# Per-layer split of the FFN down-projection between the seven-product scheme and plain products

A Trainium2 kernel in Tile, reviewed for correctness before it was run.

## The reference

~~~python
import math
import jax, jax.numpy as jnp
from jax import lax
import numpy as np
D_MODEL = 1024
BATCH = 1
SEQ = 256
DEPTH = 2
N_MIXERS = 2
N_HEADS = 16
HEAD_DIM = D_MODEL // N_HEADS
FOX_Q_BLOCK = 128
MOBA_BLOCK = 256
MOBA_TOP_K = 3
MOBA_Q_CHUNK = 32
REL_BUCKETS = 32
REL_MAX_DIST = 128
D_FF = ((8 * D_MODEL // 3 + 255) // 256) * 256
PLE_DIM = 256
RMS_EPS = 1e-6
N_FOX = (DEPTH + 1) // 2
N_MOBA = DEPTH // 2
kernel_name = "hybrid_fox_moba_t5bias_swiglu_ple"
def _rmsnorm(x, g):
    x32 = x.astype(jnp.float32)
    y = x32 * lax.rsqrt(jnp.mean(x32 * x32, axis=-1, keepdims=True) + RMS_EPS)
    return (y * g.astype(jnp.float32)).astype(x.dtype)
def _heads(t):
    b, s, _ = t.shape
    return t.reshape(b, s, N_HEADS, HEAD_DIM).transpose(0, 2, 1, 3)
def _merge_heads(o):
    b, h, s, d = o.shape
    return o.transpose(0, 2, 1, 3).reshape(b, s, h * d)
def _t5_bucket(rel):
    n = jnp.maximum(rel, 0)
    max_exact = REL_BUCKETS // 2
    nf = jnp.maximum(n, 1).astype(jnp.float32)
    large = max_exact + (jnp.log(nf / max_exact) / math.log(REL_MAX_DIST / max_exact)
                         * (REL_BUCKETS - max_exact)).astype(jnp.int32)
    large = jnp.minimum(large, REL_BUCKETS - 1)
    return jnp.where(n < max_exact, n, large)
def _fox_attention(q, k, v, log_f):
    b, h, s, d = q.shape
    nb = s // FOX_Q_BLOCK
    scale = HEAD_DIM ** -0.5
    c = jnp.cumsum(log_f, axis=-1)
    qb = q.reshape(b, h, nb, FOX_Q_BLOCK, d).transpose(2, 0, 1, 3, 4)
    cqb = c.reshape(b, h, nb, FOX_Q_BLOCK).transpose(2, 0, 1, 3)
    key_pos = jnp.arange(s)
    def block(args):
        qblk, cq, j = args
        t = j * FOX_Q_BLOCK + jnp.arange(FOX_Q_BLOCK)
        logits = jnp.einsum('bhqd,bhkd->bhqk', qblk, k).astype(jnp.float32) * scale
        logits = logits + cq[..., None] - c[:, :, None, :]
        logits = jnp.where(key_pos[None, :] <= t[:, None], logits, -jnp.inf)
        probs = jax.nn.softmax(logits, axis=-1).astype(v.dtype)
        return jnp.einsum('bhqk,bhkd->bhqd', probs, v)
    out = lax.map(block, (qb, cqb, jnp.arange(nb)))
    return out.transpose(1, 2, 0, 3, 4).reshape(b, h, s, d)
def _moba_attention(q, k, v, rel_table):
    b, h, s, d = q.shape
    scale = HEAD_DIM ** -0.5
    nblk = -(-s // MOBA_BLOCK)
    pad = nblk * MOBA_BLOCK - s
    kp = jnp.pad(k, ((0, 0), (0, 0), (0, pad), (0, 0)))
    vp = jnp.pad(v, ((0, 0), (0, 0), (0, pad), (0, 0)))
    kb = kp.reshape(b, h, nblk, MOBA_BLOCK, d)
    vb = vp.reshape(b, h, nblk, MOBA_BLOCK, d)
    kmean = jnp.mean(kb.astype(jnp.float32), axis=3).astype(q.dtype)
    n_sel = min(MOBA_TOP_K, nblk)
    n_chunks = s // MOBA_Q_CHUNK
    qc = q.reshape(b, h, n_chunks, MOBA_Q_CHUNK, d).transpose(2, 0, 1, 3, 4)
    table_ht = rel_table.T.astype(jnp.float32)
    bi = jnp.arange(b)[:, None, None, None]
    hi = jnp.arange(h)[None, :, None, None]
    hi5 = jnp.arange(h)[None, :, None, None, None]
    blk_ids = jnp.arange(nblk)
    in_blk = jnp.arange(MOBA_BLOCK)
    def chunk(args):
        qblk, ci = args
        t = ci * MOBA_Q_CHUNK + jnp.arange(MOBA_Q_CHUNK)
        own = (ci * MOBA_Q_CHUNK) // MOBA_BLOCK
        gate = jnp.einsum('bhqd,bhnd->bhqn', qblk, kmean).astype(jnp.float32)
        gate = jnp.where(blk_ids < own, gate, -jnp.inf)
        _, idx = lax.top_k(gate, n_sel)
        sel_valid = idx < own
        kg = kb[bi, hi, idx]
        vg = vb[bi, hi, idx]
        s_g = jnp.einsum('bhqd,bhqnkd->bhqnk', qblk, kg).astype(jnp.float32) * scale
        pos_g = idx[..., None] * MOBA_BLOCK + in_blk
        rel_g = t[None, None, :, None, None] - pos_g
        s_g = s_g + table_ht[hi5, _t5_bucket(rel_g)]
        s_g = jnp.where(sel_valid[..., None], s_g, -jnp.inf)
        ko = lax.dynamic_slice_in_dim(kp, own * MOBA_BLOCK, MOBA_BLOCK, axis=2)
        vo = lax.dynamic_slice_in_dim(vp, own * MOBA_BLOCK, MOBA_BLOCK, axis=2)
        s_o = jnp.einsum('bhqd,bhkd->bhqk', qblk, ko).astype(jnp.float32) * scale
        rel_o = t[:, None] - (own * MOBA_BLOCK + in_blk)[None, :]
        s_o = s_o + table_ht[:, _t5_bucket(rel_o)][None]
        s_o = jnp.where(rel_o >= 0, s_o, -jnp.inf)
        logits = jnp.concatenate(
            [s_g.reshape(b, h, MOBA_Q_CHUNK, n_sel * MOBA_BLOCK), s_o], axis=-1)
        probs = jax.nn.softmax(logits, axis=-1).astype(v.dtype)
        p_g = probs[..., :n_sel * MOBA_BLOCK].reshape(b, h, MOBA_Q_CHUNK, n_sel, MOBA_BLOCK)
        p_o = probs[..., n_sel * MOBA_BLOCK:]
        return (jnp.einsum('bhqnk,bhqnkd->bhqd', p_g, vg)
                + jnp.einsum('bhqk,bhkd->bhqd', p_o, vo))
    out = lax.map(chunk, (qc, jnp.arange(n_chunks)))
    return out.transpose(1, 2, 0, 3, 4).reshape(b, h, s, d)
def setup_inputs(seed: int = 0) -> dict:
    key = jax.random.key(seed)
    ks = jax.random.split(key, 20)
    f32 = jnp.float32
    D, H = D_MODEL, N_HEADS
    res_scale = (2.0 * DEPTH) ** -0.5
    def nrm(k, shape, scale):
        return jax.random.normal(k, shape, f32) * scale
    return {
        "x": nrm(ks[0], (BATCH, SEQ, D), 1.0),
        "p": nrm(ks[1], (DEPTH, BATCH, SEQ, PLE_DIM), 1.0),
        "attn_norm_g": 1.0 + nrm(ks[2], (DEPTH, D), 0.02),
        "fox_w_in": nrm(ks[3], (N_FOX, D, 3 * D + H), D ** -0.5),
        "fox_b_f": 2.0 + nrm(ks[4], (N_FOX, H), 0.5),
        "fox_w_o": nrm(ks[5], (N_FOX, D, D), D ** -0.5 * res_scale),
        "moba_w_in": nrm(ks[6], (N_MOBA, D, 3 * D), D ** -0.5),
        "moba_w_o": nrm(ks[7], (N_MOBA, D, D), D ** -0.5 * res_scale),
        "rel_bias_table": nrm(ks[8], (REL_BUCKETS, H), 0.5),
        "ffn_norm_g": 1.0 + nrm(ks[9], (DEPTH, D), 0.02),
        "ffn_w_in": nrm(ks[10], (DEPTH, D, 2 * D_FF), D ** -0.5),
        "ffn_w_out": nrm(ks[11], (DEPTH, D_FF, D), D_FF ** -0.5 * res_scale),
        "ple_norm_g": 1.0 + nrm(ks[12], (DEPTH, D), 0.02),
        "ple_w_gate": nrm(ks[13], (DEPTH, D, D), D ** -0.5),
        "ple_w_up": nrm(ks[14], (DEPTH, PLE_DIM, D), PLE_DIM ** -0.5 * res_scale),
        "final_norm_g": 1.0 + nrm(ks[15], (D,), 0.02),
    }
def reference(x, p, attn_norm_g, fox_w_in, fox_b_f, fox_w_o, moba_w_in, moba_w_o, rel_bias_table,
              ffn_norm_g, ffn_w_in, ffn_w_out, ple_norm_g, ple_w_gate, ple_w_up, final_norm_g):
    D = D_MODEL
    h = x
    for i in range(DEPTH):
        u = _rmsnorm(h, attn_norm_g[i])
        j = i // N_MIXERS
        if i % N_MIXERS == 0:
            proj = u @ fox_w_in[j]
            q, k, v = _heads(proj[..., :D]), _heads(proj[..., D:2 * D]), _heads(proj[..., 2 * D:3 * D])
            f_logit = proj[..., 3 * D:].astype(jnp.float32) + fox_b_f[j].astype(jnp.float32)
            log_f = jax.nn.log_sigmoid(f_logit).transpose(0, 2, 1)
            o = _fox_attention(q, k, v, log_f)
            h = h + _merge_heads(o) @ fox_w_o[j]
        else:
            proj = u @ moba_w_in[j]
            q, k, v = _heads(proj[..., :D]), _heads(proj[..., D:2 * D]), _heads(proj[..., 2 * D:])
            o = _moba_attention(q, k, v, rel_bias_table)
            h = h + _merge_heads(o) @ moba_w_o[j]
        u = _rmsnorm(h, ffn_norm_g[i])
        gu = u @ ffn_w_in[i]
        h = h + (jax.nn.silu(gu[..., :D_FF]) * gu[..., D_FF:]) @ ffn_w_out[i]
        gate = jax.nn.sigmoid(_rmsnorm(h, ple_norm_g[i]) @ ple_w_gate[i])
        h = h + gate * (p[i] @ ple_w_up[i])
    return _rmsnorm(h, final_norm_g)
_drawn_inputs = setup_inputs
def setup_inputs(seed=0):
    import zlib
    import numpy as np
    out = dict(_drawn_inputs(seed))
    spreads = {}
    factors = {'attn_norm_g': 7.763, 'ffn_norm_g': 5.152, 'ple_norm_g': 8.0, 'final_norm_g': 2.865}
    for name, (base, spread) in spreads.items():
        noise = np.random.default_rng([zlib.crc32(name.encode()), seed]).standard_normal(out[name].shape)
        drawn = base * np.exp(spread * noise) if base else spread * noise
        out[name] = __import__('jax').numpy.asarray(drawn.astype(out[name].dtype))
    for name, factor in factors.items():
        out[name] = (out[name] * factor).astype(out[name].dtype)
    return out
~~~

## The kernel before

This version passed the check below.

Parts that the change does not touch are left out, as marked.

~~~python
import math
from contextlib import ExitStack, nullcontext
import numpy as np
import concourse.bass as bass
import concourse.tile as tile
from concourse import mybir
from concourse._compat import with_exitstack
F32 = mybir.dt.float32
F32R = mybir.dt.float32r
AF = mybir.ActivationFunctionType
ALU = mybir.AluOpType
P = 128
S = 256
D = 1024
KT = D // P
H = 16
DH = 64
NP = H // 2
DFF = 2816
FT = DFF // P
SEVEN = FT - 6
DP = 256
EPS = 1e-6
BUCKETS = 32
MAX_DIST = 128
BIG = 1e30
HW = 1024
HC = 512
GC = 32
NCHUNK = 54
UP = 4 * NCHUNK - 13
WARM = 9
GN = 64
CST = 528
EARLY = 4
VISITS = (((), (), ()), ((), (0, 1, 2), ()), ((0, 1, 2), (3, 4), (0, 1, 2)), ((3, 4), (5, 6, 7), (3, 4)))
XK = ((0, 1, 0), (1, 2, 2), (2, 3, 3), (3, 4, 4), (4, 8, 4))
def x_size(c):
    return P * ((XK[c][1] - XK[c][0]) * S + (0 if c else GN))
def x_at(c):
    return XK[c][2] * P * HW + sum(x_size(i) for i in range(c))
def w_at(i):
    return i * P * HW + sum(x_size(c) for c in range(len(XK)) if XK[c][2] <= i)
RAW = 6
RVW = 384
LINE = 64
APART = 16
FAR, NEAR = 48, 104
ENTRY = 2
FURTHER = 8
_LO2, _BOTH1_BACK, _BOTH1, _BOTH2, _HI1, _LO1 = ((0, 0), (2, 8), 0), ((1, -8), (1, -8), 0), ((1, 8), (1, 8), 0), \
    ((2, 8), (2, 8), 0), ((1, 8), (0, 0), 0), ((0, 0), (1, 8), 0)
_BOTH2_BACK, _LO1_BACK, _HI1_BACK, _HI2, _LO2_FAR = ((2, -8), (2, -8), 0), ((0, 0), (1, -8), 0), ((1, -8), (0, 0), 0), \
    ((2, 8), (0, 0), 0), ((0, 0), (2, 8), 64)
FORMS = {(_l, 0, _j): _HI2 for _l in range(2) for _j in (0, 4, 6)}
FORMS.update({(_l, "wo", _n): _HI2 for _l in range(2) for _n in (0, 4)})
@with_exitstack
def trunk(ctx: ExitStack, tc: tile.TileContext, pt, w, cst, gf, out):
    nc = tc.nc
    one = ctx.enter_context(tc.tile_pool(name="one", bufs=1))
    work = ctx.enter_context(tc.tile_pool(name="work", bufs=2))
    tiny = ctx.enter_context(tc.tile_pool(name="tiny", bufs=2))
    ps = ctx.enter_context(tc.tile_pool(name="ps", bufs=8, space=bass.MemoryType.PSUM))
    dram = ctx.enter_context(tc.tile_pool(name="dram", bufs=1, space=bass.MemoryType.DRAM))
    def bank(name):
        return ps.tile([P, 512], F32, tag="bank", name=name)
    def f32(ap):
        return ap.bitcast(F32)
    mm = nc.tensor.matmul
    def mm3(o, a, b, start, stop):
        (ah, al), (bh, bl) = a, b
        mm(o, ah, bh, start=start, stop=False, skip_group_check=True)
        mm(o, ah, bl, start=False, stop=False, skip_group_check=True)
        return mm(o, al, bh, start=False, stop=stop, skip_group_check=True).ins
    first_line = one.tile([P, 32], F32, name="first_line")
    ones = first_line[:, 0:1]
    nc.gpsimd.memset(ones, 1.0)
    warm = first_line[:, 8:9]
    def table(func, after=None):
        nc.scalar.activation(warm, ones if after is None else after, func)
    def packed(a, at, n):
        return bass.AP(tensor=a.tensor, offset=a.offset + at, ap=[[n, P], [1, n]])
    gx = one.tile([P, GN + KT * S + GN], F32, name="gx")
    gn = gx[:, 0:7 * KT].rearrange("p (n k) -> p n k", k=KT)
    hx = gx[:, GN:GN + KT * S].rearrange("p (k s) -> p k s", s=S)
    def x_blocks(c):
# ... lines 87 to 94 left out
    for _ in range(WARM):
        mm(cold, still.to_broadcast([P, P]), still.to_broadcast([P, 512]), start=True, stop=True)
    fg = work.tile([P, KT, GC], F32, tag="e", bufs=6, name="fg")
    nc.gpsimd.memset(fg, 0.0)
    cs = one.tile([P, CST], F32, name="cs")
# ... lines 100 to 103 left out
    def half(at=0, entry=0, form=None, after=0):
        i = state["next"]
        state["next"] += 1
        raw = work.tile([P, HW], F32, tag="raw", bufs=RAW, name=f"raw{i}")
        ht = work.tile([P, HW + 2 * LINE], F32R, tag="whi", bufs=6, name=f"whi{i}")
        hi = ht[:, at:at + HW]
        lt = work.tile([P, HW + 2 * LINE], F32R, tag="wlo", bufs=6, name=f"wlo{i}")
# ... lines 111 to 140 left out
        for q in range(parts):
            c = slice(q * HW // parts, (q + 1) * HW // parts)
            nc.sync.dma_start(raw[:, c], packed(w, w_at(i) + q * P * HC, HW // parts))
            if q == 0 and i < EARLY:
                first_blocks(i)
            nc.scalar.activation(hi[:, c], raw[:, c], AF.Copy)
            nc.vector.tensor_tensor(lo[:, c], raw[:, c], f32(hi[:, c]), op=ALU.subtract)
        return hi, lo
    def sevenfold():
        i = state["next"]
        state["next"] += 1
        raw, more = [work.tile([P, 4, S], F32, tag="raw", bufs=RAW, name=f"{n}{i}") for n in ("raw", "sums")]
# ... lines 153 to 157 left out
        for q, (src, ats) in enumerate(((raw[:, 1:4], (FAR, 0)), (more, (FAR, FAR)))):
            n = src.shape[1]
            ts = [work.tile([P, HW + 2 * LINE], F32R, tag=f"w{x}", bufs=6, name=f"w{x}{i}_{q}") for x in ("hi", "lo")]
# ... lines 161 to 170 left out
    class Norm:
        def __init__(self, n):
            self.n = n
            self.both = work.tile([P, KT, 2, S], F32R, tag="act", name=f"g{n}")
# ... lines 175 to 186 left out
        def square(self, hf):
            for m in (4 * hf, 4 * hf + 2):
                src = hx[:, m:m + 2].rearrange("p m s -> p (m s)")
                if m == 0:
                    self.ss = work.tile([P, HC], F32, tag="ss", bufs=1, name=f"ss{self.n}")
                    nc.scalar.activation(self.ss, src, AF.Square)
                    continue
                sq = work.tile([P, HC], F32, tag="t2k", bufs=3, name=f"sq{self.n}_{m}")
                nc.scalar.activation(sq, src, AF.Square)
                nc.vector.tensor_tensor(self.ss, self.ss, sq, op=ALU.add)
            if hf:
                nc.vector.tensor_tensor(self.ss[:, 0:S], self.ss[:, 0:S], self.ss[:, S:2 * S], op=ALU.add)
                if self.n < 5:
                    self.sh = work.tile([P, S], F32R, tag="t2k", bufs=3, name=f"sh{self.n}")
                    half_ = work.tile([P // 2, S], F32, tag="sg", name=f"low{self.n}")
# ... lines 202 to 207 left out
        def by_rows(self, pr):
            n = self.n
            mm(pr[:, 0:S], every, self.sh, start=True, stop=True, skip_group_check=True)
            ry = work.tile([P, 2, S], F32, tag="t2k", bufs=3, name=f"ry{n}")
            y, a = ry[:, 0], ry[:, 1]
            self.y = y[:, 0:1]
            self.row = work.tile([P, 2, S], F32, tag="row", name=f"row{n}")
# ... lines 215 to 222 left out
            self.col = tiny.tile([P, 2], F32, tag="col", name=f"col{n}")
# ... lines 224 to 245 left out
    nhalf = tiny.tile([P, 2], F32, bufs=1, name="nhalf")
    nc.gpsimd.memset(nhalf, -0.5)
    zero = work.tile([H, S], F32, tag="pt", bufs=6, name="zero")
    nc.gpsimd.memset(zero, 0.0)
    vf = one.tile([P, 2, D], F32, name="vf")
    every = one.tile([P, 2 * P], F32R, name="every")
# ... lines 252 to 256 left out
    def tokens(o, x, t, w, start, stop):
        at = slice(t * P, (t + 1) * P)
        return mm3(o, (x[0][:, at], x[1][:, at]), w, start, stop)
    def pair_unit(bks, c, wt, x, ts=(0, 1), mid=None):
        for kk in range(2):
            k = 2 * c + kk
            if kk and mid:
                mid()
            for t in ts:
                tokens(bks[t], x(k), t, [w[:, kk * HC:(kk + 1) * HC] for w in wt], k == 0, k == KT - 1)
    def feature_unit(bks, wt, off, x, start, stop):
        hi, lo = wt
        for m in range(4):
            o = bks[m // 2][:, (m % 2) * S:(m % 2 + 1) * S]
            mm3(o, (hi[off + m], lo[off + m]), x, start and m % 2 == 0, stop)
    def residual(hf, bks):
        for b in range(2):
# ... lines 274 to 276 left out
    def fox_bias(nm):
# ... lines 278 to 280 left out
        for k in range(KT - groups, -1, -groups):
            for g in range(groups):
                mm(pf[GC * g:GC * g + GC, :S], fg[:, k + g], hx[:, k + g], start=(k == KT - groups), stop=(k == 0),
                   skip_group_check=True)
        parts = [work.tile([H, S], F32, tag="pt", bufs=6, name=f"fparts{g}") for g in range(1, groups)]
        with tc.issue_after(nm.cast):
# ... lines 287 to 290 left out
        def rest():
            with tc.high_priority():
                f = work.tile([H, S], F32, tag="pt", bufs=6, name="f")
                nc.vector.tensor_tensor(f, parts[0], nm.row[:H, 1], op=ALU.mult)
                nc.vector.tensor_scalar(f, f, bfs, None, op0=ALU.add)
                a = work.tile([H, S], F32, tag="pt", bufs=6, name="fabs")
# ... lines 297 to 300 left out
                cum = work.tile([H, S], F32, tag="pt", bufs=6, name="cum")
                nc.vector.tensor_tensor_scan(cum, f, zero, 0.0, ALU.add, ALU.add)
                cd = dram.tile([H, S], F32, name="cd")
                nc.scalar.dma_start(cd, cum)
            both = work.tile([P, H * 3 * P], F32, tag="bias", bufs=1, name="bias0")
# ... lines 306 to 309 left out
            def masked(js):
                if js:
# ... lines 312 to 314 left out
                    nc.vector.tensor_tensor(c[:, h, P:S], c[:, h, P:S], masks, op=ALU.add)
            return (lambda i: (first[:, i], c[:, i])), masked
        return rest
    rv = work.tile([H, RVW], F32, tag="e", bufs=6, name="rv")
# ... lines 319 to 325 left out
    def moba_bias():
        d1 = dram.tile([H, RVW], F32, name="d1")
        nc.sync.dma_start(d1, rv)
        d2 = [dram.tile([P, 4, RVW], F32, name=f"d2_{g}") for g in range(4)]
# ... lines 330 to 333 left out
        def load(g):
            if g == 0:
                bias.append(work.tile([P, H, 2 * P], F32, tag="bias", bufs=1, name="bias1"))
# ... lines 337 to 342 left out
    def attention(layer, nm, mid, early, nf):
        vb = [bank(f"v{layer}_{b}") for b in range(4)]
        for c in range(4):
            wt = [early.pop(0) if early else half() for _ in range(2)]
            for kk in range(2):
                hi, lo = wt[kk]
                k = 2 * c + kk
                if layer == 1 and k == 3:
                    nm.turn(1)
                    nm.square(1)
                units = [(t, hf) for hf in range(2) for t in range(2)]
                if layer == 0 and k < 3:
                    for part, n in ((part, n) for part in (units[0:2], units[2:4]) for n in range(3)):
                        x, wt_ = ((nm.hi, hi), (nm.lo, hi), (nm.hi, lo))[n]
                        for t, hf in part:
                            mm(vb[2 * t + hf], x[:, k, t * P:(t + 1) * P], wt_[:, hf * HC:(hf + 1) * HC],
                               start=(k == 0 and n == 0), stop=False, skip_group_check=True)
                else:
                    for t, hf in units:
                        if layer == 0 and k == 5 and (t, hf) == units[0]:
                            rest = mid(nm)
                        if layer == 0 and k == 5 and (t, hf) == units[2]:
                            nm.root()
                            table(AF.Exp, nm.y)
                        if layer == 0 and k == 6 and (t, hf) == units[2]:
                            bias, masked = rest()
                        cols = slice(hf * HC, (hf + 1) * HC)
                        tokens(vb[2 * t + hf], nm.k(k), t, (hi[:, cols], lo[:, cols]), k == 0, k == KT - 1)
                if layer == 0 and k == 3:
                    nm.square(0)
                    nm.square(1)
                if layer == 0 and k == 5:
                    distances()
            if layer == 1:
                moba[1](c)
            if layer == 1 and c == 1:
                table(AF.Abs_reciprocal_sqrt, nm.ss[:, 0:1])
            if layer == 1 and c == 2:
                nm.root()
                table(AF.Exp, nm.y)
# ... lines 383 to 391 left out
        o = work.tile([P, NP, 2, S], F32R, tag="act", name=f"o{layer}")
# ... lines 393 to 396 left out
        def project(j):
# ... lines 398 to 402 left out
            t = work.tile([P, 2, S], F32, tag="qkt", bufs=4, name=f"qkt{layer}_{j}")
# ... lines 404 to 406 left out
        def scores(js):
            for j in js:
                t = qk.pop(j)
                sps = [bank(f"sp{layer}_{2 * j + s}") for s in range(2)]
                for cols, qs, ks in ((first_q, slice(0, P), slice(0, P)), (last_q, slice(P, S), slice(0, S))):
                    for d, sp in zip(heads, sps):
                        mm(sp[:, cols], t[d, 0, qs], t[d, 1, ks], start=True, stop=True, skip_group_check=True)
                mn = tiny.tile([P, 2, 4], F32, tag="mn", bufs=6, name=f"mn{layer}_{j}")
                rc = tiny.tile([P, 2, 2], F32, tag="rc", bufs=6, name=f"rc{layer}_{j}")
                es = [work.tile([P, 3 * P], F32, tag="e", bufs=6, name=f"e{layer}_{2 * j + s}") for s in range(2)]
# ... lines 417 to 421 left out
                        n = 2 * s + q
                        nc.scalar.activation(es[s][:, at], es[s][:, at], AF.Exp, scale=-1.0, bias=mn[:, 0, n:n + 1],
                                             accum_out=mn[:, 1, n:n + 1])
                nc.vector.reciprocal(rc.rearrange("p s q -> p (s q)"), mn[:, 1])
                for s in range(2):
                    for q, at in enumerate((first_q, last_q)):
                        nc.vector.tensor_scalar(es[s][:, at], es[s][:, at], rc[:, s, q:q + 1], None, op0=ALU.mult)
                    sm[2 * j + s] = es[s]
        def transposes(js, shared=False):
            for i in [2 * j + s for j in js for s in range(2)]:
                e = sm.pop(i)
                pp = bank(f"pp{layer}_{i}")
                for q in range(3):
                    nc.tensor.transpose(pp[:, q * P:(q + 1) * P], e[:, q * P:(q + 1) * P], ident)
                t = work.tile([P, 3 * P], F32, tag="pt", bufs=6, name=f"pt{layer}_{i}")
                if shared and i // 2 == js[0]:
                    nc.vector.tensor_copy(t, pp[:, 0:3 * P])
                else:
                    nc.scalar.activation(t, pp[:, 0:3 * P], AF.Copy)
                pts[i] = t
        def values(js):
            done = None
            for j in js:
                po = bank(f"po{layer}_{j}")
                tt = [pts.pop(2 * j + s) for s in range(2)]
                for t, qs, ps_ in ((0, slice(0, S), slice(0, S)), (1, slice(P, S), slice(S, S + P))):
                    for s, d in enumerate(heads):
                        c = (2 * j + s) * DH
                        done = mm(po[d, qs], vf[:, t, c:c + DH], tt[s][:, ps_], start=(t == 0), stop=(t == 1),
                                  skip_group_check=True)
                split(oh[:, j], ol[:, j], po[:, :S])
            return done
        for g in range(NP // 2):
            at = project(2 * g)
            if layer == 0 and VISITS[g][1]:
                with tc.issue_after(at):
                    masked(VISITS[g][1])
            with tc.issue_after(out) if layer == 0 and g == NP // 2 - 1 else nullcontext():
                out = project(2 * g + 1)
            for work_of, js in zip((transposes, scores, values), VISITS[g]):
                work_of(js)
        if layer == 0:
            moba.extend(moba_bias())
        wb = [[bank(f"wo{layer}_{hf}_{t}") for t in range(2)] for hf in range(2)]
        def wo(hf, c):
            wt = blocks(form=FORMS.get((layer, "wo", 2 * c + hf)))
            for kk in range(2):
                k = 2 * c + kk
                feature_unit(wb[hf], wt, 4 * kk, (oh[:, k], ol[:, k]), k == 0, k == KT - 1)
        wo(0, 0)
        wo(1, 0)
        wo(0, 1)
        wo(1, 1)
        transposes((NP - 3, NP - 2, NP - 1), True)
        done = values((NP - 3, NP - 2, NP - 1))
        with tc.issue_after(done.ins):
            wo(0, 2)
            wo(1, 2)
        wo(0, 3)
        residual(0, wb[0])
        nf.turn(0)
        wo(1, 3)
        residual(1, wb[1])
        nf.square(0)
    def ffn(layer, nm, filler, np_):
        acc, seven = {}, []
        prod, quarters, diff = {}, {}, {}
        def up(fs):
            bks = {f: bank(f"gu{layer}_{f}") for f in fs}
            def step(f, a, wt, k, start):
                o = bks[f][:, a * S:(a + 1) * S]
                if f == a == k == 0:
                    for n, (w_, x) in enumerate(((wt[0][k], nm.k(k)[0]), (wt[1][k], nm.k(k)[0]), (wt[0][k], nm.k(k)[1]))):
                        mm(o, w_, x, start=n == 0, stop=False, skip_group_check=True)
                else:
                    mm3(o, (wt[0][k], wt[1][k]), nm.k(k), start, k == KT - 1)
            if fs[0] == 0:
                wts = {f: (blocks(), blocks()) for f in fs}
                for k in range(KT):
                    if k == 3:
                        nm.turn(1)
                        nm.square(1)
                    if k == 6:
                        table(AF.Abs_reciprocal_sqrt, nm.ss[:, 0:1])
                    for f in fs:
                        for a in range(2):
                            step(f, a, wts[f][a], k, k == 0 and a == 0)
                nm.root()
                table(AF.Silu, nm.y)
                return fs, bks
            for a in range(2):
                wt = blocks()
                for k in range(KT):
                    if (fs[0], a, k) == (2, 0, 4):
                        gated(*early)
                    step(fs[0], a, wt, k, k == 0)
            gated(fs, bks)
        def gated(fs, bks):
            for f in fs:
                t = work.tile([P, 2, S], F32, tag="t2k", bufs=3, name=f"gut{layer}_{f}")
                nc.vector.tensor_tensor(t, bks[f].rearrange("p (a s) -> p a s", s=S), nm.rows(), op=ALU.mult)
                if f >= SEVEN:
                    sg = work.tile([P, S], F32, tag="sg", name=f"sg{layer}_{f}")
                else:
                    if f % 2 == 0:
                        quarters[f // 2] = work.tile([P, 2, S], F32, tag="tt", bufs=3, name=f"tt{layer}_{f}")
                    sg = quarters[f // 2][:, f % 2]
                nc.scalar.activation(sg, t[:, 0], AF.Silu)
                nc.vector.tensor_tensor(sg, sg, t[:, 1], op=ALU.mult)
                th = work.tile([P, S], F32R, tag="e", bufs=6, name=f"fh{layer}_{f}")
                tl = work.tile([P, S + APART], F32R, tag="pt", bufs=6, name=f"fl{layer}_{f}")[:, APART:APART + S]
                split(th, tl, sg)
                prod[f] = th, tl
                if f < SEVEN and f % 2:
                    differences(f // 2)
        def differences(i):
            q = quarters.pop(i).rearrange("p k (t s) -> p (k t) s", s=P)
            d = work.tile([P, 4, P], F32, tag="tt", bufs=3, name=f"dif{layer}_{i}")
            nc.vector.tensor_tensor(d[:, 0:2], q[:, 2:3].to_broadcast([P, 2, P]), q[:, 0:4:3], op=ALU.subtract)
            nc.vector.tensor_tensor(d[:, 2], q[:, 3], d[:, 0], op=ALU.subtract)
            nc.vector.tensor_tensor(d[:, 3], q[:, 1], d[:, 2], op=ALU.subtract)
            dh, dl = [work.tile([P, 4, P], F32R, tag="qkt", bufs=4, name=f"d{x}{layer}_{i}") for x in "hl"]
            split(dh, dl, d)
            diff[i] = dh, dl
        def products(i):
            b11, b22, b21, x1, x2, x3, x4 = sevenfold()
            (a11, a21), (_, a22) = [[[x[:, t * P:(t + 1) * P] for x in prod[2 * i + k]] for t in range(2)] for k in range(2)]
            a3, a7, a1, a6 = [[x[:, n] for x in diff[i]] for n in range(4)]
            m43, m1, m52, m76 = seven
            lo_first, lo_mid, lo_last = ((1, 0), (0, 0), (0, 1)), ((0, 0), (1, 0), (0, 1)), ((0, 0), (0, 1), (1, 0))
            for o, at, new, a, b, order in ((m43, 0, 1, a22, b21, lo_first), (m52, 1, 1, a21, b11, lo_first),
                                            (m52, 0, 0, a11, x2, lo_first), (m1, 0, 1, a1, x3, lo_last),
                                            (m76, 1, 1, a6, x1, lo_last), (m76, 0, 0, a7, x4, lo_last),
                                            (m43, 1, 0, a3, b22, lo_mid)):
                for n, (x, y) in enumerate(order):
                    mm(o[:, at * S:(at + 1) * S], a[x], b[y], start=bool(new) and i == 0 and n == 0,
                       stop=i == SEVEN // 2 - 1 and n == 2, skip_group_check=True)
        def combined():
            m43, m1, m52, m76 = [b.rearrange("p (a s) -> p a s", s=S) for b in seven]
            m = work.tile([P, 2, S], F32, tag="t2k", bufs=3, name=f"m43_{layer}")
            nc.scalar.activation(m, m43, AF.Copy)
            c = work.tile([P, 4, S], F32, tag="bias", bufs=1, name=f"c{layer}")
            nc.vector.tensor_tensor(c[:, 2], m[:, 0], m52[:, 1], op=ALU.add)
            nc.vector.tensor_tensor(c[:, 1], m[:, 1], m52[:, 0], op=ALU.add)
            o = c[:, 0:4:3]
            nc.vector.tensor_tensor(o, m, m52, op=ALU.subtract)
            nc.vector.tensor_tensor(o, o, m1[:, 0:1].to_broadcast([P, 2, S]), op=ALU.add)
            nc.vector.tensor_tensor(o, o, m76, op=ALU.add)
            return c.rearrange("p (t n) s -> p t (n s)", n=2)
        def turned(c):
            bks = [bank(f"fc{layer}_{b}") for b in range(2)]
            for m in range(4):
                for t in range(2):
                    nc.tensor.transpose(bks[m // 2][:, (m % 2) * S + t * P:(m % 2) * S + (t + 1) * P],
                                        c[:, t, m * P:(m + 1) * P], ident)
            with tc.high_priority():
                residual(0, bks)
        def down(f):
            wt = blocks(after=APART)
            for i in range(2):
                feature_unit(acc[1], wt, 4 * i, prod[f + i], f + i == 0, False)
            if f < SEVEN:
                products(f // 2)
        def last(f, hf, mid=None):
            wt = blocks(form={(FT - 2, 0): _BOTH1, (FT - 2, 1): _BOTH1}.get((f, hf)) if layer else None, after=APART)
            for i in range(2):
                if i and mid:
                    mid()
                feature_unit(acc[hf], wt, 4 * i, prod[f + i], hf == 0 and f + i == SEVEN, f + i == FT - 1)
        early = up([0, 1])
        for f in range(2, FT, 2):
            up([f])
            up([f + 1])
            if layer == 0 and f in (6, 8, 10, 12):
                moba[0](f // 2 - 3)
            if f == FT - 6:
                pp = filler()
            if f == 2:
                seven.extend(bank(f"fs{layer}_{t}") for t in range(4))
                acc[1] = [bank(f"fo{layer}_1_{t}") for t in range(2)]
            if f < FT - 2:
                down(f - 2)
            if f == SEVEN:
                c = combined()
            if f == SEVEN + 2:
                turned(c)
        acc[0] = [bank(f"fo{layer}_0_{t}") for t in range(2)]
        last(SEVEN, 0)
        last(FT - 4, 0)
        filler(pp)
        last(FT - 2, 0)
        residual(0, acc[0])
        last(FT - 4, 1)
        np_.turn(0)
        if layer == 0:
            np_.square(0)
        else:
            by_token(np_, 0)
        last(FT - 2, 1)
        residual(1, acc[1])
    def ple_in(layer):
        p32 = work.tile([P, 2, S], F32, tag="t2k", bufs=3, name=f"p32_{layer}")
        nc.sync.dma_start(p32, pt[:, layer])
        phi = work.tile([P, 2, S], F32R, tag="phi", bufs=1, name=f"phi{layer}")
        plo = work.tile([P, 2, S], F32R, tag="plo", bufs=1, name=f"plo{layer}")
        split(phi, plo, p32)
        return phi, plo
    def ple_up(layer, pp):
        phi, plo = pp
        bks = [bank(f"pu{layer}_{b}") for b in range(4)]
        if layer == 0:
            wt = [blocks(), blocks()]
            ut = work.tile([P, KT, S], F32, tag="bias", bufs=1, name="ut0")
            for hf in range(2):
                for k in range(2):
                    feature_unit(bks[2 * hf:2 * hf + 2], wt[k], 4 * hf, (phi[:, k], plo[:, k]), k == 0, k == 1)
                for b in range(2):
                    m = 4 * hf + 2 * b
                    nc.scalar.activation(ut[:, m:m + 2].rearrange("p m s -> p (m s)"), bks[2 * hf + b], AF.Copy)
            return ut
        wt = [half(), half()]
        both = work.tile([P, 4, D], F32, tag="bias", bufs=1, name="ut1")
        token["h"] = both[:, 2:4]
        for hf in range(2):
            cols = slice(hf * HC, (hf + 1) * HC)
            for t in range(2):
                bk, c = bks[2 * hf + t], cols
                if hf and t:
                    bk, c = bk[:, 0:S], slice(HC, HC + S)
                for k in range(2):
                    tokens(bk, (phi[:, k], plo[:, k]), t, [w[:, c] for w in wt[k]], k == 0, k == 1)
                nc.scalar.activation(both[:, t, c], bk, AF.Copy)
        token["p"] = phi, plo
        return both
    token = {}
    def by_token(nm, hf):
        h = token["h"]
        if hf == 0:
            nm.sums = tiny.tile([P, 2, 2], F32, tag="sums", bufs=1, name="sums")
        for t in range(2):
            tp = bank(f"tp{hf}_{t}")
            for m in range(4):
                nc.tensor.transpose(tp[:, m * P:(m + 1) * P], hx[:, 4 * hf + m, t * P:(t + 1) * P], ident)
            at = h[:, t, hf * HC:(hf + 1) * HC]
            nc.scalar.activation(at, tp, AF.Copy)
            sq = work.tile([P, HC], F32, tag="t2k", bufs=3, name=f"sqt{hf}_{t}")
            nc.scalar.activation(sq, at, AF.Square, accum_out=nm.sums[:, hf, t:t + 1])
        if hf:
            ms = tiny.tile([P, 2], F32, tag="ms", name=f"ms{nm.n}")
            nc.vector.tensor_tensor(ms, nm.sums[:, 0], nm.sums[:, 1], op=ALU.add)
            nc.vector.tensor_scalar(ms, ms, 1.0 / D, EPS, op0=ALU.mult, op1=ALU.add)
            nm.col = tiny.tile([P, 2], F32, tag="col", name=f"col{nm.n}")
            nc.gpsimd.tensor_tensor(nm.col, ms, nhalf, op=ALU.pow)
    def ple_first(nm, ut, nx):
        bks = [[bank(f"pg0_{hf}_{b}") for b in range(2)] for hf in range(2)]
        def gate(hf):
            for b in range(2):
                m = 4 * hf + 2 * b
                sg = work.tile([P, HC], F32, tag="t2k", bufs=3, name=f"pgt0_{m}")
# ... lines 681 to 686 left out
        def products(hf, c):
            wt = blocks(form=_BOTH1 if (hf, c) == (0, 3) else None)
            for kk in range(2):
                k = 2 * c + kk
                feature_unit(bks[hf], wt, 4 * kk, nm.k(k), k == 0, k == KT - 1)
                if (hf, k) == (1, 0):
                    gate(0)
# ... lines 694 to 708 left out
    def ple(layer, nm, ut, nx):
# ... lines 710 to 712 left out
        def gate(bk, t, c0, c1, u=None):
            at = slice(c0, c1)
            sg = work.tile([P, HC], F32, tag="t2k", bufs=3, name=f"pgt{layer}_{t}_{c0}")[:, 0:c1 - c0]
# ... lines 716 to 719 left out
        for c in range(4):
            if c == 0:
                nm.turn(1)
            pair_unit(bks[0], c, half(NEAR if c == 3 else 0), nm.k, mid=(lambda: by_token(nm, 1)) if c == 1 else None)
            if c == 1:
                table(AF.Sigmoid, nm.col[:, 0:1])
        for t in range(2):
            gate(bks[0][t], t, 0, HC)
        end = work.tile([P, 3, D], F32, tag="act", name="end")
        gb, ys = end[:, 2], end[:, 0:2]
        nc.sync.dma_start(gb, bass.AP(tensor=gf.tensor, offset=gf.offset, ap=[[0, P], [1, D]]))
        ss = tiny.tile([P, 2, 3], F32, tag="ssf", bufs=1, name="ssf")
        ms = tiny.tile([P, 2, 2], F32, tag="msf", bufs=1, name="msf")
        col = tiny.tile([P, 2], F32, tag="col", name="colf")
        def square(t, i, c0, c1):
            sq = work.tile([P, S], F32, tag="sg", name=f"sqf{t}_{i}") if i else \
                work.tile([P, HC], F32, tag="t2k", bufs=3, name=f"sqf{t}_{i}")
# ... lines 737 to 743 left out
        uraw, uhi, ulo = [work.tile([P, 2, S], F32R if i else F32, tag="qkt", bufs=4, name=f"u{i}") for i in range(3)]
# ... lines 745 to 750 left out
        def part(t, i):
            c0 = HC + i * S
            at = slice(c0, c0 + S)
            gate(own if t and i else bks[1][t], t, c0, c0 + S, uown[:, 0:S] if t and i else None)
            if t:
                sq = work.tile([P, S], F32, tag="sg", name=f"sqf1_{1 + i}")
                nc.vector.tensor_tensor_reduce(sq, h[:, t, at], h[:, t, at], 1.0 / D, ms[:, t, i:i + 1],
                                               ALU.mult, ALU.add, col[:, 1:2] if i else ms[:, t, 1:2])
            else:
# ... lines 760 to 762 left out
                else:
                    nc.vector.tensor_tensor(ms[:, t, 1:2], ms[:, t, 0:1], ss[:, t, 1:2], op=ALU.add)
            if not (t and i):
                nc.vector.tensor_tensor(ys[:, t, at], h[:, t, at], gb[:, at], op=ALU.mult)
        def rows(t, c0, c1, queue):
# ... lines 768 to 787 left out
                        tokens(uown[:, 0:S], [p[:, k] for p in token["p"]], 1, (uhi[:, k], ulo[:, k]), k == 0, k == 1)
            part(1, i)
        root(1)
        r = col[:, 1:2]
        nc.scalar.activation(ys[:, 1, 0:HC], ys[:, 1, 0:HC], AF.Copy, scale=r)
        rows(1, 0, HC, nc.scalar)
        nc.vector.tensor_scalar(ys[:, 1, HC:HC + S], ys[:, 1, HC:HC + S], r, None, op0=ALU.mult)
        rows(1, HC, HC + S, nc.sync)
        nc.vector.scalar_tensor_tensor(ys[:, 1, HC + S:D], h[:, 1, HC + S:D], r, gb[:, HC + S:D], op0=ALU.mult, op1=ALU.mult)
        rows(1, HC + S, D, nc.sync)
    for layer in range(2):
        nf = Norm(3 * layer + 1)
        if layer == 0:
            attention(0, nm, fox_bias, first, nf)
        else:
            attention(1, nm, lambda _: (lambda: moba[2]), [], nf)
        got = []
        np_ = Norm(3 * layer + 2)
        ffn(layer, nf, lambda pp=None: ple_in(layer) if pp is None else got.append(ple_up(layer, pp)), np_)
        nm = Norm(3) if layer == 0 else None
        ple(layer, np_, got[0], nm)
def _rows(a):
    return list(a.reshape(-1, P, D))
def _cols(a, b):
    n = a.shape[1] // P
    t = np.stack([a, b]).reshape(2, KT, P, n, P)
    return list(t.transpose(3, 0, 2, 1, 4).reshape(2 * n, P, HW))
def _wide(a, c, hf):
    t = a[c * P:(c + 2) * P, hf * HC:(hf + 1) * HC]
    return t.reshape(2, P, HC).transpose(1, 0, 2).reshape(P, HW)
def _quarters(a, c):
    t = a[c * P:(c + 2) * P, 0:HC].reshape(2, P, 2, S)
    return np.concatenate([t[0, :, 1], t[0, :, 0], t[1, :, 1], t[1, :, 0]], 1)
def _buckets():
    n = S - 1 - np.arange(S)
    half = BUCKETS // 2
    nf = np.maximum(n, 1).astype(np.float32)
    large = half + (np.log(nf / np.float32(half)) / np.float32(math.log(MAX_DIST / half))
                    * np.float32(BUCKETS - half)).astype(np.int32)
    return np.where(n < half, n, np.minimum(large, BUCKETS - 1))
def _runs():
    b = _buckets()
    edges = [0] + [m for m in range(1, S) if b[m] != b[m - 1]] + [S]
    assert len(edges) == BUCKETS + 1 and b[0] == BUCKETS - 1
    return list(zip(edges, edges[1:]))
def kernel(x, p, attn_norm_g, fox_w_in, fox_b_f, fox_w_o, moba_w_in, moba_w_o, rel_bias_table,
           ffn_norm_g, ffn_w_in, ffn_w_out, ple_norm_g, ple_w_gate, ple_w_up, final_norm_g):
    import concourse.bacc as bacc
    from concourse.bass_utils import run_bass_kernel_spmd
    ar = lambda a: np.asarray(a)
    x, p = ar(x), ar(p)
    fw, mw = ar(fox_w_in)[0], ar(moba_w_in)[0]
    fin, fout = ar(ffn_w_in), ar(ffn_w_out)
    seq = []
    for i in range(2):
        wi = fw if i == 0 else mw
        wo = ar(fox_w_o)[0] if i == 0 else ar(moba_w_o)[0]
        seq += _rows(wi[:, 2 * D:3 * D])
        seq += _cols(wi[:, :D], wi[:, D:2 * D])
        seq += [_wide(wo, 2 * c, hf) for hf, c in ((0, 0), (1, 0), (0, 1), (1, 1), (0, 2), (1, 2), (0, 3), (1, 3))]
        a = _cols(fin[i][:, :DFF], fin[i][:, DFF:])
        seq += a[0:4]
        for f in range(2, FT, 2):
            seq += a[2 * f:2 * f + 4]
            if f < FT - 2:
                seq += [_wide(fout[i], f - 2, 1)] + [_quarters(fout[i], f - 2)] * (f <= SEVEN)
        seq += [_wide(fout[i], f, 0) for f in (SEVEN, FT - 4)]
        seq += _rows(ar(ple_w_up)[i])
        seq += [_wide(fout[i], f, hf) for f, hf in ((FT - 2, 0), (FT - 4, 1), (FT - 2, 1))]
        seq += [_wide(ar(ple_w_gate)[i], 2 * c, hf) for hf in range(2) for c in range(4)]
    assert len(seq) == 4 * NCHUNK
    for i in range(EARLY):
        seq[i] = np.concatenate([seq[i][:, :HC], seq[i][:, HC:]])
    g = [ar(attn_norm_g)[0], ar(ffn_norm_g)[0], ar(ple_norm_g)[0],
         ar(attn_norm_g)[1], ar(ffn_norm_g)[1], ar(ple_norm_g)[1], ar(final_norm_g)]
    gains = np.stack(g).reshape(7, KT, P).transpose(2, 0, 1)
    tri = np.where(np.arange(P)[None, :] > np.arange(P)[:, None], np.float32(BIG), np.float32(0))
    cst = np.zeros((P, CST), np.float32)
    cst[:, 0:P], cst[:, P:2 * P] = np.eye(P), tri
    cst[:, 2 * P:3 * P] = fw[:, 3 * D:].reshape(KT, P, H).transpose(1, 0, 2).reshape(P, -1)
    cst[0:H, 3 * P:3 * P + BUCKETS], cst[0:H, 3 * P + BUCKETS] = ar(rel_bias_table).T[:, ::-1], ar(fox_b_f)[0]
    xs = x[0].T.reshape(KT, P, S).transpose(1, 0, 2)
    for k0, k1, i in reversed(XK):
        b = xs[:, k0:k1].reshape(P, -1)
        if k0 == 0:
            b = np.concatenate([gains.reshape(P, -1), np.zeros((P, GN - 7 * KT), np.float32), b], 1)
        seq.insert(i, b)
    w = np.concatenate([b.ravel() for b in seq])
    ins = {
        "pt": p[:, 0].transpose(0, 2, 1).reshape(2, DP // P, P, S).transpose(2, 0, 1, 3),
        "w": w,
        "cst": cst,
        "gf": ar(final_norm_g)[None, :],
    }
    ins = {k: np.ascontiguousarray(v) for k, v in ins.items()}
    nc = bacc.Bacc("TRN2", target_bir_lowering=False, num_devices=1)
    args = [nc.dram_tensor(k, v.shape, mybir.dt.from_np(v.dtype), kind="ExternalInput").ap()
            for k, v in ins.items()]
    out = nc.dram_tensor("out", (S, D), F32, kind="ExternalOutput").ap()
    with tile.TileContext(nc) as tc:
        trunk(tc, *args, out)
    r = run_bass_kernel_spmd(nc, [ins], core_ids=[0])
    return r.results[0]["out"].reshape(1, S, D)
~~~

## The change

The first half of the FFN down-projection's output columns is computed with a seven-product (Strassen-like) scheme on pairs of F tiles, and the remaining F tiles use plain products. The change makes the split per layer: layer 0 now runs nine pairs (18 of 22 F tiles) through the scheme and layer 1 keeps eight. One plain weight block is exchanged for one more quarter block in layer 0, and the host's weight order follows. With the later split, the combined result of layer 0 is turned and added to the residual in the middle of the only remaining plain block before the PLE up-projection.

~~~diff
--- before.py
+++ after.py
@@ -17,9 +17,9 @@
 DH = 64
 NP = H // 2
 DFF = 2816
 FT = DFF // P
-SEVEN = FT - 6
+SEVEN = (FT - 4, FT - 6)
 DP = 256
 EPS = 1e-6
 BUCKETS = 32
 MAX_DIST = 128
@@ -483,9 +483,9 @@
         wo(1, 3)
         residual(1, wb[1])
         nf.square(0)
     def ffn(layer, nm, filler, np_):
-        acc, seven = {}, []
+        acc, seven, sevens = {}, [], SEVEN[layer]
         prod, quarters, diff = {}, {}, {}
         def up(fs):
             bks = {f: bank(f"gu{layer}_{f}") for f in fs}
             def step(f, a, wt, k, start):
@@ -519,9 +519,9 @@
         def gated(fs, bks):
             for f in fs:
                 t = work.tile([P, 2, S], F32, tag="t2k", bufs=3, name=f"gut{layer}_{f}")
                 nc.vector.tensor_tensor(t, bks[f].rearrange("p (a s) -> p a s", s=S), nm.rows(), op=ALU.mult)
-                if f >= SEVEN:
+                if f >= sevens:
                     sg = work.tile([P, S], F32, tag="sg", name=f"sg{layer}_{f}")
                 else:
                     if f % 2 == 0:
                         quarters[f // 2] = work.tile([P, 2, S], F32, tag="tt", bufs=3, name=f"tt{layer}_{f}")
@@ -531,9 +531,9 @@
                 th = work.tile([P, S], F32R, tag="e", bufs=6, name=f"fh{layer}_{f}")
                 tl = work.tile([P, S + APART], F32R, tag="pt", bufs=6, name=f"fl{layer}_{f}")[:, APART:APART + S]
                 split(th, tl, sg)
                 prod[f] = th, tl
-                if f < SEVEN and f % 2:
+                if f < sevens and f % 2:
                     differences(f // 2)
         def differences(i):
             q = quarters.pop(i).rearrange("p k (t s) -> p (k t) s", s=P)
             d = work.tile([P, 4, P], F32, tag="tt", bufs=3, name=f"dif{layer}_{i}")
@@ -554,9 +554,9 @@
                                             (m76, 1, 1, a6, x1, lo_last), (m76, 0, 0, a7, x4, lo_last),
                                             (m43, 1, 0, a3, b22, lo_mid)):
                 for n, (x, y) in enumerate(order):
                     mm(o[:, at * S:(at + 1) * S], a[x], b[y], start=bool(new) and i == 0 and n == 0,
-                       stop=i == SEVEN // 2 - 1 and n == 2, skip_group_check=True)
+                       stop=i == sevens // 2 - 1 and n == 2, skip_group_check=True)
         def combined():
             m43, m1, m52, m76 = [b.rearrange("p (a s) -> p a s", s=S) for b in seven]
             m = work.tile([P, 2, S], F32, tag="t2k", bufs=3, name=f"m43_{layer}")
             nc.scalar.activation(m, m43, AF.Copy)
@@ -579,16 +579,16 @@
         def down(f):
             wt = blocks(after=APART)
             for i in range(2):
                 feature_unit(acc[1], wt, 4 * i, prod[f + i], f + i == 0, False)
-            if f < SEVEN:
+            if f < sevens:
                 products(f // 2)
         def last(f, hf, mid=None):
             wt = blocks(form={(FT - 2, 0): _BOTH1, (FT - 2, 1): _BOTH1}.get((f, hf)) if layer else None, after=APART)
             for i in range(2):
                 if i and mid:
                     mid()
-                feature_unit(acc[hf], wt, 4 * i, prod[f + i], hf == 0 and f + i == SEVEN, f + i == FT - 1)
+                feature_unit(acc[hf], wt, 4 * i, prod[f + i], hf == 0 and f + i == sevens, f + i == FT - 1)
         early = up([0, 1])
         for f in range(2, FT, 2):
             up([f])
             up([f + 1])
@@ -600,15 +600,18 @@
                 seven.extend(bank(f"fs{layer}_{t}") for t in range(4))
                 acc[1] = [bank(f"fo{layer}_1_{t}") for t in range(2)]
             if f < FT - 2:
                 down(f - 2)
-            if f == SEVEN:
+            if f == sevens:
                 c = combined()
-            if f == SEVEN + 2:
+            if f == sevens + 2:
                 turned(c)
         acc[0] = [bank(f"fo{layer}_0_{t}") for t in range(2)]
-        last(SEVEN, 0)
-        last(FT - 4, 0)
+        if sevens < FT - 4:
+            last(sevens, 0)
+            last(FT - 4, 0)
+        else:
+            last(FT - 4, 0, lambda: turned(c))
         filler(pp)
         last(FT - 2, 0)
         residual(0, acc[0])
         last(FT - 4, 1)
@@ -849,10 +852,10 @@
         seq += a[0:4]
         for f in range(2, FT, 2):
             seq += a[2 * f:2 * f + 4]
             if f < FT - 2:
-                seq += [_wide(fout[i], f - 2, 1)] + [_quarters(fout[i], f - 2)] * (f <= SEVEN)
-        seq += [_wide(fout[i], f, 0) for f in (SEVEN, FT - 4)]
+                seq += [_wide(fout[i], f - 2, 1)] + [_quarters(fout[i], f - 2)] * (f <= SEVEN[i])
+        seq += [_wide(fout[i], f, 0) for f in range(SEVEN[i], FT - 2, 2)]
         seq += _rows(ar(ple_w_up)[i])
         seq += [_wide(fout[i], f, hf) for f, hf in ((FT - 2, 0), (FT - 4, 1), (FT - 2, 1))]
         seq += [_wide(ar(ple_w_gate)[i], 2 * c, hf) for hf in range(2) for c in range(4)]
     assert len(seq) == 4 * NCHUNK
~~~

## The check

The check is the build for the chip, then a run in the instruction-level simulator with its race detector on. The run must end, and the outputs must be finite and agree with the reference within bounds. The ways it can end:

A. it passes
B. a data race: two accesses to the same memory (SBUF, PSUM or DRAM) that nothing orders, a PSUM bank conflict among them
C. a semaphore race: a wait that different increments can meet, or an increment or clear that is not ordered with a wait and can change what the wait sees
D. deadlock or hang: instructions wait on each other for ever, whether the build finds the cycle, the simulator stops, or the run times out
E. NaN or inf turns up in an output or on the way
F. wrong values: finite, but they differ from the reference by more than the check allows
G. a read of memory that was never written or still holds another tile's data, or an access out of bounds
H. the build refuses the kernel: no space, an operand or instruction that the hardware rules do not allow, or a check of the builder such as low-precision accumulation
I. the chip stops the program with an error

## The review, before the run

Constants: `FT = DFF // P` = 22. `sevens` is 18 in layer 0 and 16 in layer 1. The loop `for f in range(2, FT, 2)` visits 2, 4, ..., 18, 20.

**Weight stream.** In layer 0 the kernel calls `products` when `f < sevens`, so `down(0)` to `down(16)` give nine `sevenfold()` reads. The host emits quarters for `f <= SEVEN[i]`, which is f = 2..18, also nine. Then `range(18, 20, 2)` gives one block for `last(FT - 4, 0)`. The PLE rows and the last three blocks follow in consumption order. Layer 0 gains one quarter block and loses one wide block, so `4 * NCHUNK` and `UP` still hold. Safe.

**Accumulation flags.** `stop=i == sevens // 2 - 1` is i = 8, the last product. `acc[0]` starts at `f + i == sevens` = 18, which is the first unit of `last(18, 0)`. Safe. F tiles 0..17 go through the scheme and 18..21 through plain products, so each is meant to count once.

**When results are ready.** `gated` for f = 17 calls `differences(8)`. `down(16)` runs at f = 18, and `combined()` follows it in the same trip. Safe.

**Slots.**
- `prod` tiles: 16 and 17 are now released after `down(16)`, so fewer than before are live at f = 20 (tags `e` and `pt`, 6 each).
- Tags `tt` and `qkt` repeat the steady pattern once more.
- The `bias` slot (bufs=1) holds `c` until its last transpose, which precedes the first write of `ut0` in program order.

**PSUM banks.** During the loop there are 4 `fs`, 2 `fo1` and 2 `gu`, which is 8. After `combined()` the four `fs` banks are free. In the mid call there are 2 `acc[1]`, 2 `acc[0]` and 2 `fc`, which is 6. `ple_up` then needs 4 beside the 4 accumulators, again 8, once `residual` has drained `fc`. No cycle, and Tile orders the accesses.

**Least trusted: the calls of `turned(c)`.** The loop keeps `if f == sevens + 2: turned(c)`.
- Layer 1: 16 + 2 = 18 is visited once. `sevens < FT - 4` (16 < 18) takes the branch without a mid call, so there is one call.
- Layer 0: 18 + 2 = 20, and 20 is in `range(2, 22, 2)`. `down` is skipped there by `f < FT - 2`, but the `turned` test is not under that guard, so it fires. After the loop, 18 < 18 is false, so `last(FT - 4, 0, lambda: turned(c))` runs, and `if i and mid: mid()` fires once at i = 1. That makes two calls.

Each call transposes the whole of `c` into fresh banks and ends in `residual(0, bks)`, the same helper that adds `wb` and `acc` into `hx`. Its body is not shown, but every other use requires it to accumulate. `c` is still intact at the second call, so nothing faults. `hx[:, 0:4]` simply receives the contribution of F tiles 0..17 twice.

**Size of the error.** With `ffn_norm_g` scaled by 5.152, gate and up values are about 5 rms and their silu product is around 18 rms. With `D_FF ** -0.5 * 0.5` weights, the FFN output is about 9 rms, larger than the incoming x. Doubling 18/22 of it in half the features changes h at first order. Layer 1 and the final norm cannot remove this, because only half the features are affected. The values stay finite.

**Other ways to fail first.** The second call reuses the names `fc0_0` and `fc0_1`. Tiles made in loops repeat names by default, so a refusal is unlikely. The extra writes to `hx` go through Tile's tracking, so no race is expected. All bytes of `c` are written: indices 1 and 2 directly, 0 and 3 through `c[:, 0:4:3]`.

A 3%, B 1%, C 1%, D 2%, E 1%, F 89%, G 1%, H 2%, I 0%.

Forecast: F.

## The result

The version gave wrong values.

~~~text
output 0 (1, 256, 1024): relative error 5.423e-01 (under 2e-2 is asked for); farthest at (0, 88, 414): 5.424204349517822 for -2.7685587406158447
~~~

## Why

**The fault.** In layer 0 the combined result of the seven-product scheme is added to the residual twice. The change sets `SEVEN = (FT - 4, FT - 6)`. With `FT` = 22, `sevens` is 18 in layer 0 and 16 in layer 1. It adds a second place that calls `turned(c)` and leaves the first one reachable.

Layer 0, in code order, over `for f in range(2, FT, 2)` (2, 4, ..., 18, 20):

- Trip f = 18: `down(16)` issues the ninth and last `products`, then `if f == sevens:` runs `c = combined()`.
- Trip f = 20: `if f < FT - 2:` is false, so `down` is skipped. The next tests are not under that guard. `if f == sevens + 2:` is 20 == 20, so `turned(c)` runs. It transposes `c` into two banks and ends in `residual(0, bks)`.
- After the loop: `if sevens < FT - 4:` is 18 < 18, which is false. The other branch, `last(FT - 4, 0, lambda: turned(c))`, reaches `if i and mid:` at i = 1 and calls `turned(c)` again.

The tile `c` is still whole at that point. Its tag `bias` has one slot, and in layer 0 the next tile of that tag is `ut0` in `ple_up`, which comes later. So the second call reads valid data and every access is ordered. Features 0 to 511 of `hx` receive the contribution of F tiles 0 to 17 twice.

Layer 1 has one call: 16 + 2 = 18 is visited once, and 16 < 18 takes the branch without a `mid`. The version before also had one call per layer, at f = 18.

**The message.** The inputs scale `ffn_norm_g` by 5.152. Gate and up values are then about 5 rms, the silu product about 18, and the FFN output about 9 after weights of scale 0.5 / sqrt(`D_FF`). The input `x` is about 1. By this estimate the surplus term is comparable in size to the true residual in half of its features. It then passes through the PLE, layer 1 and the final norm. A finite output with relative error 5.423e-01 fits that, though the exact figure is not derived here. That the farthest element is feature 414, in the first half, proves little, since layer 1 mixes all features.

**Repair.** None is shown. The smallest one that keeps the call in the middle of `last` is to make the test in the loop `if f == sevens + 2 and f < FT - 2:`. Layer 0 then skips it at f = 20, and layer 1 still takes it at f = 18. Dropping the lambda instead, so that the other branch reads `last(FT - 4, 0)`, also leaves one call per layer. By reading, each removes the cause and does not merely quiet the check. Both are not run.

**Lines with nothing to do with it.** The host order matches the kernel: nine quarter blocks for f = 2 to 18, then one wide block from `range(18, 20, 2)`. The flags match too: `stop` falls at i = 8, and `start` for `acc[0]` at `f + i == sevens` = 18. The four `fs` banks are read by `combined()` after the last product.

**Not settled.** The body of `residual` is left out; that it adds to `hx` is inferred from its other uses. No run isolates the double addition. A second, smaller fault is not excluded.

## On a chip

The same wrong result should come out on a chip, because the instruction stream itself transposes all of `c` twice and adds it to the residual twice, and no timing or ordering is involved. This rests on the code; no chip run is shown.

## The review in hindsight

The forecast was right, and the cause it named is the one that the code supports. The deciding step was to evaluate the loop's own test with layer 0's number, "20 is in `range(2, 22, 2)`", and to see that the `turned` test "is not under that guard". Joined to the branch after the loop, that gave two calls against one in layer 1.

The review also checked that `c` is still intact at the second call and that the banks suffice. This argued against a stale read or a deadlock as the first failure and left wrong values as the likeliest. The size estimate showed that the surplus could not hide under the tolerance.

One figure is loose. "Doubling 18/22 of it" is a share of the summed tiles. If their contributions are independent, the surplus has about sqrt(18/22), or 0.9, of the FFN output's rms. The conclusion does not change.

## What to carry to other kernels

When a change moves a once-only step to a new place for some parameter values, evaluate the old place's condition for those same values and count the calls per case. A call that accumulates into a buffer and runs twice need not break any ordering, slot or initialisation rule, so the comparison with the reference may be all that shows it. When a constant becomes a per-layer value, walk each layer's loop to its last trip, including tests that stand outside the guard on the line above.
